# A change to a kernel

A Trainium2 kernel in raw Bass. Each change is traced through the code before it is run; then its result is given, and at the end why.

## The inputs

From the reference program:

~~~python
D_MODEL = 2048
BATCH = 1
SEQ = 256
DEPTH = 1
CONV_CH = 1024
CONV_K = 31
N_HEADS = 8
QK_NOPE = 128
QK_ROPE = 64
V_HEAD = 128
QK_HEAD = QK_NOPE + QK_ROPE
Q_LORA = 768
KV_LORA = 512
ATTN_CH = N_HEADS * V_HEAD
MIX_WIDTH = CONV_CH + ATTN_CH
IN_COLS = 2 * CONV_CH + Q_LORA + KV_LORA + QK_ROPE
ROPE_THETA = 10000.0
Q_BLOCK = 128
D_FF = ((8 * D_MODEL // 3 + 255) // 256) * 256
EPS = 1e-6
POOL_WIDTH = D_MODEL // 2
POOL_WINDOWS = (2, 4, 8, 16)
POOL_GROUP = POOL_WIDTH // len(POOL_WINDOWS)
LRU_WIDTH = D_MODEL // 2
LRU_HEADS = 8
LRU_HEAD_DIM = LRU_WIDTH // LRU_HEADS
CONV_WIDTH = 4
LRU_C = 8.0
MIX_WIDTH_2 = POOL_WIDTH + LRU_WIDTH
IN_PROJ_WIDTH = POOL_WIDTH + 2 * LRU_WIDTH
PEER_HEADS = 8
PEER_N_KEYS = 128
PEER_N_EXPERTS = PEER_N_KEYS * PEER_N_KEYS
PEER_D_KEY = 256
PEER_HALF = PEER_D_KEY // 2
PEER_TOPK = 16
PEER_CHUNK = 128
_drawn_inputs = setup_inputs
def setup_inputs(seed=0):
    out = dict(first_inputs(seed))
    for name, value in second_inputs(seed + 1).items():
        if name != "x":
            out[name + "_2"] = value
    return out
def setup_inputs(seed=0):
    import zlib
    import numpy as np
    out = dict(_drawn_inputs(seed))
    spreads = {}
    factors = {'conv_ln_b': 3.154,
     'norm1_g_2': 3.928,
     'pool_b_2': 7.617,
     'pool_scale_2': 18.987,
     'conv_b_2': 12.506,
     'gate_a_b_2': 64.0,
     'gate_x_b_2': 50.406,
     'norm2_g_2': 30.272,
     'norm_f_g_2': 7.851}
    for name, (base, spread) in spreads.items():
        noise = np.random.default_rng([zlib.crc32(name.encode()), seed]).standard_normal(out[name].shape)
        drawn = base * np.exp(spread * noise) if base else spread * noise
        out[name] = __import__('jax').numpy.asarray(drawn.astype(out[name].dtype))
    for name, factor in factors.items():
        out[name] = (out[name] * factor).astype(out[name].dtype)
    return out
~~~

## The kernel

This version passes the check below. Parts that the changes do not touch are left out, as marked.

~~~python
from contextlib import ExitStack
import numpy as np
import concourse.bass as bass
from concourse import mybir
ALU = mybir.AluOpType
ACT = mybir.ActivationFunctionType
AX = mybir.AxisListType
F32 = mybir.dt.float32
F32R = mybir.dt.float32r
I32 = mybir.dt.int32
U32 = mybir.dt.uint32
P = 128
S = 256
TT = S // P
D = 2048
DT = D // P
CONV_CH = 1024
CT = CONV_CH // P
CONV_K = 31
HEADS = 8
NOPE, ROPE, VH = 128, 64, 128
QK = NOPE + ROPE
QLT = 768 // P
KVT = 512 // P
DFF = 5632
FT = DFF // P
EPS = 1e-6
ROPE_THETA = 10000.0
SCALE = float(QK) ** -0.5
MASKED = -1e30
POOL_WINDOWS = (2, 4, 8, 16)
WMAX = max(POOL_WINDOWS)
LRU_C = 8.0
LCONV = 4
PH = 8
NKEY = 128
TOPK = 16
HSLOTS = TT * TOPK
# ... lines 39 to 45 stand in the diff
    for i in range(len(blocks) + LAG):
        for k in range(TOPK):
            if i < len(blocks):
                order.append(("u", *blocks[i], k))
            if i >= LAG:
                order.append(("v", *blocks[i - LAG], k))
    return order
def row_user(table, t, n, k):
    if table == "u":
        return "dot"
    return "sum" if t == TT - 1 and n >= PH - LAG and k % 2 == 0 else "add"
ROW_ORDER = row_order()
ROW_AT = {what: j for j, what in enumerate(ROW_ORDER)}
ROWS_ALL = 17
ROWS_AT = {0: range(2), 2: range(2, 4), 8: range(4, 6), 20: range(6, 7), 24: range(7, 9), 31: range(9, 11), 37: range(11, 13),
           43: range(13, ROWS_ALL)}
ROWS_FREE = {2: 1, 8: 2, 20: 4, 24: 5, 31: 6, 37: 7, 43: PH}
def row_buffers():
    before, uses, count, plan = {}, {}, {}, []
    ring, base = [], 0
    for j, what in enumerate(ROW_ORDER):
        if j in ROWS_AT:
            turn = (j - base) % len(ring) if ring else 0
            ring, base = [*ROWS_AT[j], *ring[turn:], *ring[:turn]], j
        b = ring[(j - base) % len(ring)]
# ... lines 71 to 74 left out
        before[b] = (user, count[user])
    return plan
ROW_PLAN = row_buffers()
RING = 4
UNIT = 2048
KU = 8
# ... lines 81 to 83 left out
def unit_plan():
# ... lines 85 to 91 left out
    for name, n, split in seq:
        unit[name], piece[name], plain[name] = len(free), n_piece, n_plain
        for _ in range(n):
            loads.append({"uq": 4}.get(name, 1) + (loads[-RING] if len(loads) >= RING else 0))
# ... lines 96 to 111 left out
PARAM_TILES = (
    (("pre_mix_norm", 16), ("q_norm", 6), ("kv_norm", 4), ("conv_b", 8), ("conv_ln_g", 8), ("conv_ln_b", 8),
# ... lines 114 to 119 left out
def param_columns():
    at, col = {}, 0
    for tile in PARAM_TILES:
        for name, rows in tile:
            at[name] = col
            col += rows
    return at, col
def build(nc, A, out):
    PC, NPARAM = param_columns()
    with ExitStack() as ctx:
# ... lines 130 to 134 left out
        for name, words in (("raw", RING * UNIT), ("whi", 4 * 1024), ("wlo", 4 * 1024), ("xhi", DT * S), ("xlo", DT * S),
                            ("res", DT * S), ("tmp", DT * S), ("mix", DT * S), ("arena", 10240), ("rest", 4736), ("spare", 960)):
# ... lines 137 to 140 left out
        raw = sb("raw", "raw", 0, [P, RING, UNIT])
        whi = sb("whi", "whi", 0, [P, 4, KU, P], F32R)
        wlo = sb("wlo", "wlo", 0, [P, 4, KU, P], F32R)
        x_split = sb("x_split", "xhi", 0, [P, DT, 2, S], F32R)
        xhi, xlo = x_split[:, :, 0, :], x_split[:, :, 1, :]
        res = sb("res", "res", 0, [P, DT, S])
        tmp = sb("tmp", "tmp", 0, [P, DT, S])
        mix = sb("mix", "mix", 0, [P, DT, S])
# ... lines 149 to 174 left out
        conv_a = sb("conv_a", "arena", 0, [P, CT, S])
        conv_u = sb("conv_u", "arena", 2048, [P, CT, CPAD + S])
        q_lat = sb("q_lat", "arena", 4336, [P, QLT, S])
        kv_lat = sb("kv_lat", "arena", 5872, [P, KVT, S])
        k_raw = sb("k_raw", "arena", 6896, [P, S])
        sig = sb("sig", "arena", 7152, [P, 2, 2, S])
        sq_ln = sb("sq_ln", "arena", 2048, [P, CT, S])
        rot = sb("rot", "arena", 7152, [P, HEADS // 2, S])
        mean_b = sb("mean_b", "arena", 8176, [P, S])
        angle = sb("angle", "arena", 8432, [P, S])
        cosT = sb("cosT", "arena", 8688, [P, S])
        sinT = sb("sinT", "arena", 8944, [P, S])
        k_pe = sb("k_pe", "arena", 9200, [P, S])
        q_nope = sb("q_nope", "wlo", 2048, [P, HEADS, S])
        q_pe = sb("q_pe", "whi", 3072, [P, HEADS // 2, S])
        k_nope = sb("k_nope", "xlo", 0, [P, HEADS, S])
        v_tok = sb("v_tok", "xlo", 2048, [P, TT, HEADS * VH])
        h_split = sb("h_split", "arena", 0, [P, HCH, 2, S], F32R)
        hhi, hlo = h_split[:, :, 0, :], h_split[:, :, 1, :]
        silu = sb("silu", "arena", 2 * HCH * S, [P, 2, S])
        hid = sb("hid", "arena", 2 * HCH * S + 2 * S, [P, 2, S])
        LPAD = LCONV - 1
        p_u = sb("p_u", "arena", 0, [P, 8, WMAX + S])
        l_x = sb("l_x", "arena", 2176, [P, 8, LPAD + S])
        l_i = sb("l_i", "arena", 2176, [P, 8, S])
        l_gelu = sb("l_gelu", "arena", 4248, [P, 8, S])
        l_xc = sb("l_xc", "arena", 6296, [P, 8, S])
        win = sb("win", "arena", 8344, [P, WMAX + S])
        win2 = sb("win2", "arena", 8616, [P, WMAX + S])
        edge = sb("edge", "arena", 8888, [P, len(POOL_WINDOWS), WMAX])
        p_d = tmp[:, 0:8, :]
        l_m = tmp[:, 8:16, :]
        l_r = mix[:, 8:16, :]
        acc = sb("acc", "arena", 0, [P, TT, D])
# ... lines 209 to 222 stand in the diff
        work = sb("work", "spare", 0, [P, 2, NKEY])
        cand = sb("cand", "spare", 256, [P, TOPK * TOPK])
        cand2 = sb("cand2", "spare", 512, [P, TOPK * TOPK])
        top_v = sb("top_v", "spare", 768, [P, 2, TOPK])
        top_i = sb("top_i", "spare", 800, [P, 2, TOPK], U32)
        top_f = sb("top_f", "spare", 832, [P, 2, TOPK])
        ctop = sb("ctop", "spare", 864, [P, TOPK])
        cpos = sb("cpos", "spare", 880, [P, TOPK], U32)
        cposi = sb("cposi", "spare", 896, [P, 2, TOPK], I32)
        cposf = sb("cposf", "spare", 928, [P, 2, TOPK])
        pl_all = ctx.enter_context(nc.psum_tensor("pl", [P, 2048], F32))
        pg_all = ctx.enter_context(nc.psum_tensor("pg", [P, 2048], F32))
        pl = [pl_all[:, n * 512:(n + 1) * 512] for n in range(4)]
        pg = [pg_all[:, n * 512:(n + 1) * 512] for n in range(4)]
        def parts(pair):
            v = pl_all[:, pair * 1024:(pair + 1) * 1024].rearrange("p (f h s) -> p f h s", f=2, h=2)
            return v[:, :, 0, :], v[:, :, 1, :]
        z_tok = pg_all
        pnorm = pg[3][:, 0:S]
        x_in = [sem(f"x_in{c}") for c in range(4)]
        x_gain = sem("x_gain")
        x_pairs = sem("x_pairs")
        freq_read = sem("freq_read")
        par_in = sem("par_in")
        pos_in = sem("pos_in")
        slot_full = [sem(f"slot_full{n}") for n in range(RING)]
# ... lines 249 to 296 left out
        z_scaled = sem("z_scaled")
# ... lines 298 to 323 left out
        out2_ready = sem("out2_ready")
        out2_added = sem("out2_added")
# ... lines 326 to 369 left out
        def col(name, t=0, n=1):
            return par[:, PC[name] + t:PC[name] + t + n]
        def conv_tap(k, c):
            return col("conv_w_lo", k * CT + c) if k < 16 else col("conv_w_hi", (k - 16) * CT + c)
        def plain(unit, *shape):
            n = int(np.prod(shape))
            v = raw[:, unit % RING, 0:n]
# ... lines 377 to 385 left out
        def _(sp):
            for c in range(4):
                sp.dma_start(res[:, 4 * c:4 * c + 4, :], A["x"][:, 4 * c:4 * c + 4, :]).then_inc(x_in[c], 16)
            sp.dma_start(par[:], A["par"]).then_inc(par_in, 16)
            def slot_free(unit, i=None, step=0):
                if unit < RING:
                    return
                split, count = FREE[unit - RING]
                s = w_lo if split else plain_used
                if i is None:
                    sp.wait_ge(s, count)
                else:
                    sp.wait_ge(s, i * step + (count - step))
            def split_unit(unit, src, k=KU):
                dst = raw[:, unit % RING, 0:k * CG].rearrange("p (k c) -> p k c", k=k)
                sp.dma_start(dst, src).then_inc(slot_full[unit % RING], 16)
            def block_of(w, k0, k, cols, c=CG):
                return w[0, k0 * P:(k0 + k) * P, cols:cols + c].rearrange("(k p) c -> p k c", p=P)
            def group(unit, w, cols):
                for half in range(2):
                    slot_free(unit + half)
                    split_unit(unit + half, block_of(w, half * KU, KU, cols))
            def groups(unit, n, parts, halves_first=False):
                for m in range(4):
                    j, half = (m % 2, m // 2) if halves_first else (m // 2, m % 2)
                    w, cols, step, k0, k = parts[j]
                    slot_free(unit + m)
                    split_unit(unit + m, block_of(w, k0 + half * k, k, cols), k)
                with sp.Fori(1, n) as i:
                    for j, (w, cols, step, k0, k) in enumerate(parts):
                        for half in range(2):
                            u = unit + 2 * j + half
                            slot_free(u + RING, i, 8)
                            src = w[0, (k0 + half * k) * P:(k0 + (half + 1) * k) * P, bass.ds(i * step + cols, CG)]
                            split_unit(u, src.rearrange("(k p) c -> p k c", p=P), k)
            for u in range(UNIT0["kraw"] + 1):
                slot_free(u)
                sp.dma_start(raw[:, u % RING, :], A["w_in"][u]).then_inc(slot_full[u % RING], 16)
                if u == 3:
                    sp.dma_start(angle[:].bitcast(I32), A["positions"].broadcast_to([P, S])).then_inc(pos_in, 16)
            for n in range(HEADS // 2):
                u = UNIT0["ukv"] + n
                c = 2 * (NOPE + VH)
                slot_free(u)
                sp.dma_start(plain(u, KVT, c), block_of(A["w_ukv"], 0, KVT, n * c, c)).then_inc(slot_full[u % RING], 16)
            for m in range(HEADS):
                u, n, half = UNIT0["uq"] + m, m // 2, m % 2
                slot_free(u)
                w = plain(u, QLT // 2, 2 * QK)
                for a in range(2):
                    for at, c, m in ((a * NOPE, 0, NOPE), (2 * NOPE + a * ROPE, NOPE, ROPE)):
                        src = block_of(A["w_uq"], half * QLT // 2, QLT // 2, (2 * n + a) * QK + c, m)
                        sp.dma_start(w[:, :, at:at + m], src).then_inc(slot_full[u % RING], 16)
            groups(UNIT0["out1"], 4, [(A["w_out"], j * CG, 2 * CG, 0, KU) for j in range(2)], True)
            for j, (t0, n) in enumerate(CHUNKS):
                groups(UNIT0[f"gu{j}"], n // 2, [(A[w], t0 * P, CG, 0, KU) for w in ("w_gate", "w_up")], j == 0)
                groups(UNIT0[f"down{j}"], 4, [(A["w_down"], a * CG, 2 * CG, t0, n // 2) for a in range(2)])
            for m in range(4):
                u = UNIT0["in2a"] + m
                slot_free(u)
                split_unit(u, block_of(A["w_in_2"], m // 2 * KU, KU, IN2_COLS[m % 2]))
            for n in range(2, 8):
                group(UNIT0["in2a"] + 2 * n, A["w_in_2"], IN2_COLS[n])
            for n, w in enumerate(("gate_a_w_2", "gate_x_w_2")):
                u = UNIT0["gates"] + n
                slot_free(u)
                sp.dma_start(plain(u, 8, P), A[w][0].rearrange("h p c -> p h c")).then_inc(slot_full[u % RING], 16)
            for n in range(8, 12):
                if n == 11:
                    u = UNIT0["pool"]
                    slot_free(u)
                    sp.dma_start(plain(u, 4, 2, 2 * P), A["pool_w_2"][0].rearrange("g (k p) c -> p g k c", p=P))\
                        .then_inc(slot_full[u % RING], 16)
                group(in2_unit(n), A["w_in_2"], IN2_COLS[n])
            groups(UNIT0["out2"], 4, [(A["w_out_2"], j * CG, 2 * CG, 0, KU) for j in range(2)])
            sp.wait_ge(lru_y, 8)
# ... lines 462 to 470 stand in the diff
                    sp.wait_ge(wq_used, 3)
                sp.dma_start(wq[m][:].rearrange("p k f c -> p (k f c)"), A["peer_wq_2"][m]).then_inc(wq_in[m], 16)
            sp.wait_ge(z_ready, TT)
            sp.dma_start(gain_d[0:1, :], A["norm_f_g_2"].rearrange("(a n) -> a n", a=1)).then_inc(gain_in, 16)
            for t in range(TT):
                for q in range(4):
                    sp.wait_ge(fin_out, 4 * t + q + 1)
                    sp.dma_start(out[0, t * P:(t + 1) * P, q * 512:(q + 1) * 512], acc[:, t, q * 512:(q + 1) * 512])\
                        .then_inc(stored, 16)
            sp.wait_ge(stored, 4 * 16 * TT)
        @block.gpsimd
        def _(pool):
            steps = [0]
            def link(ins):
                steps[0] += 1
                ins.then_inc(const_step, 1)
                pool.wait_ge(const_step, steps[0])
            nc.gpsimd.memset(ones[:], 1.0).then_inc(const_ready, 1)
            link(nc.gpsimd.memset(ident[:], 0.0))
            nc.gpsimd.affine_select(out=ident[:], in_=ident[:], compare_op=ALU.not_equal, fill=1.0, base=0,
                                    pattern=[[-1, P]], channel_multiplier=1).then_inc(const_ready, 1)
            HR = ROPE // 2
            link(nc.gpsimd.memset(rotT[:], 0.0))
            for c in range(0, P, HR):
# ... lines 495 to 512 left out
            for m, name in enumerate(ADDED):
                sq = {"post": mix, "postf": mix}.get(name)
# ... lines 515 to 550 left out
        def _(pe):
# ... lines 552 to 562 left out
            def wide_total(name):
# ... lines 564 to 568 left out
                last = sq_r[:, 1] if name == "n2" else mix[:, 14:16, :]
# ... lines 570 to 572 left out
            def squares(name, g):
# ... lines 574 to 577 left out
                mm(pnorm, ones[:], tmp[:, 2 * g, :], start=(g == 0), stop=False)
                last = mm(pnorm, ones[:], tmp[:, 2 * g + 1, :], start=False, stop=(g == 7))
                if g == 7:
                    last.then_inc(norm_sum, 1)
            def half_group(first, half, banks, xs=x_split, k=KU, i=None, step=0, arriving=None, step_of=4, apart=True, between=None):
                for f in range(2):
# ... lines 584 to 587 left out
                    for t in range(k):
                        w, x = whi[:, n % 4, t, :], half * k + t
# ... lines 590 to 599 left out
                    for t in range(k):
                        last = mm(banks[f][:, 0:S], wlo[:, n % 4, t, :], xs[:, half * k + t, 0, :], start=False,
# ... lines 602 to 609 left out
            def two_groups(piece, arriving, name, apart=True):
                for x in range(KU):
                    if x % 2 == 0:
                        pe.wait_ge(x_lo, SPLITS[arriving] + x // 2 + 1)
                    for q in range(4):
# ... lines 615 to 617 left out
                        w = whi[:, n % 4, x, :]
# ... lines 619 to 627 left out
                for q in range(4):
                    n = piece + q
                    pe.wait_ge(w_lo, n + 1)
                    for x in range(KU):
                        last = mm(pl[q][:, 0:S], wlo[:, n % 4, x, :], x_split[:, x, 0, :], start=False, stop=False,
# ... lines 633 to 644 left out
            for t in range(12):
# ... lines 646 to 649 left out
                last = mm(pnorm, ones[:], tmp[:, t if t < 10 else t + 2, :], start=(t == 0), stop=(t == 11))
# ... lines 651 to 657 left out
            norm_total(NI["kv"], tmp[:, 6:10, :])
# ... lines 659 to 661 left out
            pe.wait_ge(slot_full[u % RING], landed(u))
            pe.wait_ge(in1_ready, 14)
            for t in range(DT):
                last = mm(pl[2][:, 0:S], plain(u, DT, 2 * ROPE)[:, t, :], mix[:, t, :], start=(t == 0), stop=(t == DT - 1))
            last.then_inc(plain_used, 1)
            norm_total(NI["q"], tmp)
            def keys_values(n):
                u = UNIT0["ukv"] + n
                pe.wait_ge(slot_full[u % RING], landed(u))
# ... lines 671 to 681 left out
            def head_queries(n, half):
                u = UNIT0["uq"] + 2 * n + half
                pe.wait_ge(slot_full[u % RING], landed(u))
# ... lines 685 to 734 left out
            prob = tmp[:, 8:12, :].rearrange("p a b -> p (a b)")
            probT = tmp[:, 12:16, :].rearrange("p a b -> p (a b)")
# ... lines 737 to 810 left out
            for n in range(2):
                u = UNIT0["gates"] + n
                pe.wait_ge(slot_full[u % RING], landed(u))
# ... lines 814 to 822 left out
            pe.sem_inc(plain_used, 2)
            layer(PIECE0["in2b"], 1, in2_ready, 8, apart=False)
            pe.wait_ge(in2_ready, 11)
            group(PIECE0["in2b"] + 8, PAIRS[0], apart=False)
            u = UNIT0["pool"]
            pe.wait_ge(slot_full[u % RING], landed(u))
            pe.wait_ge(gates_ready, 16)
            w = plain(u, 4, 2, 2 * P)
            for g in range(4):
                pe.wait_ge(pool_d, 2 * (g + 1))
                if g >= 3:
                    pe.wait_ge(pool_y, 2 * (g - 2))
                for f in range(2):
                    for k in range(2):
                        last = mm(pg[g % 3][:, f * S:(f + 1) * S], w[:, g, k, f * P:(f + 1) * P], p_d[:, 2 * g + k, :],
                                  start=(k == 0), stop=(k == 1))
                last.then_inc(pool_done, 1)
            pe.wait_ge(pool_done, 4)
            pe.sem_inc(plain_used, 1)
            pe.wait_ge(in2_ready, 12)
            group(PIECE0["in2b"] + 12, PAIRS[1], apart=False)
            pe.wait_ge(out2_ready, 1)
            half_group(PIECE0["out2"], 0, PAIRS[0], arriving="out2")
            half_group(PIECE0["out2"] + 2, 1, PAIRS[0], arriving="out2")
            pe.wait_ge(out2_ready, 2)
# ... lines 848 to 854 stand in the diff
                    if half == 0 and tokens[0] == 0:
                        pe.wait_ge(wq_ready, n + 1)
                    w = wq[2 * n + half]
                    pe.wait_ge(wq_in[2 * n + half], 32 if n else 16)
                    for t in range(KU):
                        for f in range(2):
                            first = half == 0 and t == 0 and f == 0 and tokens[0] == 0
                            last = mm(bank[:, f * S + cols:f * S + cols + width], w[:, t, f, :],
                                      mix[:, half * KU + t, cols:cols + width], start=first,
                                      stop=(half == 1 and t == KU - 1), skip_group_check=True)
                    if half == 1:
                        last.then_inc(done, 1)
            def peer_scores(n, tokens=range(TT)):
                if n == 0 and tokens[0] == 0:
                    pe.wait_ge(q0_ready, 1)
                else:
                    pe.wait_ge(wq_ready, n + 3)
                if n >= 2:
                    pe.wait_ge(sc_ready, 2 * (n - 1))
                for t in tokens:
                    for half in range(2):
                        m = 2 * t + half
                        last = mm(pl[2 + n % 2][:, m * P:(m + 1) * P], qh[:, n % 2, half, t * P:(t + 1) * P],
                                  keysT[:, half * PH + n, :], start=True, stop=True)
                last.then_inc(sc_done, 1)
            def token_rows(t):
                pe.wait_ge(norm_inv, NI["n2"] + 1)
                for m in range(4 * t, 4 * t + 4):
                    f4 = m % 4
                    if m == 4:
                        pe.wait_ge(rstd_tok, 1)
                    elif m == 5:
                        pe.wait_ge(sc_ready, 1)
                    elif m >= 6:
                        pe.wait_ge(tok_r, m - 1)
                    bank = pg[f4] if t == 0 else pl[3 - m % 2]
                    for f in range(4):
                        last = nc.tensor.transpose(bank[:, f * P:(f + 1) * P],
# ... lines 893 to 898 stand in the diff
            for t in range(TT):
                last = nc.tensor.transpose(pl[3][:, t * P:(t + 1) * P], rstd[:, t * P:(t + 1) * P], ident[:])
            last.then_inc(rstd_T, 1)
            token_rows(0)
            token_rows(1)
            queries(0, tokens=(1,))
            queries(1)
            pe.wait_ge(tok_r, 8)
            peer_scores(0, (1,))
            peer_scores(1)
            for n in range(2, PH):
                queries(n)
                if n > 2:
                    peer_scores(n - 1)
            peer_scores(PH - 1)
            def add_row(t, n, k):
                b, use, at, _ = ROW_PLAN[ROW_AT["v", t, n, k]]
                pe.wait_ge(diag_ready, at)
                pe.wait_ge(row_full[b], 16 * use)
                final = t == 1 and (n, k) == (PH - 1, TOPK - 1)
                before_final = t == 1 and (n, k) == (PH - 1, TOPK - 3)
                for q in (0, 1, 2) if final else (3, 0, 1, 2):
                    last = mm(pl[q], diag[:, (at - 1) % 4, :], row[b][:, q * 512:(q + 1) * 512],
                              start=(t == 1 and n == 0 and k == 0),
                              stop=(final or t == 0 and (n, k) == (PH - 1, TOPK - 1) or before_final and q == 3),
# ... lines 924 to 941 left out
            for n in range(PH):
                if n == PH - LAG + 1:
# ... lines 944 to 948 left out
        def _(act):
            activation = nc.scalar.activation
            def copy(o, i):
                return nc.scalar.activation(o, i, ACT.Copy)
# ... lines 953 to 966 left out
            def weights_hi(unit, piece, k=KU, i=None, step=0, halves=(0, 1), after=None, parts=(0, 1)):
                for half in halves:
                    u = unit + half
                    act.wait_ge(slot_full[u % RING], landed(u) if i is None else i * (2 * step) + landed(u))
                    w = raw[:, u % RING, 0:k * CG].rearrange("p (k f c) -> p k f c", k=k, f=2)
                    for f in parts:
                        n = piece + 2 * half + f
                        if after:
                            act.wait_ge(hi_used, after)
                        elif n >= 4:
                            act.wait_ge(piece_used, n - 3 if i is None else i * step + (n - 3))
                        copy(whi[:, n % 4, 0:k, :], w[:, :, f, :]).then_inc(w_hi, 1)
            def input_hi(ready, gain, unit, piece, after):
                def square(t):
                    activation(tmp[:, t:t + 2, :], res[:, t:t + 2, :], ACT.Square).then_inc(norm_sq, 1)
                for t in range(0, DT, 2):
                    if t >= 12:
                        weights_hi(unit, piece, halves=(0,), after=after, parts=(t // 2 - 6,))
                    act.wait_ge(ready, t // 2 + 1)
                    activation(xhi[:, t, :], res[:, t, :], ACT.Copy, scale=col(gain, t))
                    activation(xhi[:, t + 1, :], res[:, t + 1, :], ACT.Copy, scale=col(gain, t + 1)).then_inc(x_hi, 1)
                    if t < 12:
                        square(t)
                weights_hi(unit, piece, halves=(1,), after=after, parts=(0,))
                square(12)
                square(14)
                weights_hi(unit, piece, halves=(1,), after=after, parts=(1,))
            for c in range(4):
# ... lines 995 to 1000 stand in the diff
                act.wait_ge(norm_out, t + 2)
                copy(xhi[:, t:t + 2, :], mix[:, t:t + 2, :]).then_inc(x_hi, 1)
                if t == 6:
                    weights_hi(UNIT0["in1"], PIECE0["in1"], halves=(0,), parts=(1,))
            weights_hi(UNIT0["in1"], PIECE0["in1"], halves=(1,))
            def in1_out(g):
                act.wait_ge(piece_used, PIECE0["in1"] + 4 * (g + 1))
                a, b = PAIRS[g % 2]
                if g < 8:
                    j = g // 2
                    if g % 2 == 0:
                        dst, fn = conv_a[:, 2 * j:2 * j + 2, :], ACT.Copy
                    else:
                        dst, fn = sig[:, j % 2], ACT.Sigmoid
                        if j >= 2:
                            act.wait_ge(u_ready, j - 1)
                else:
                    j = g - 8
                    dst, fn = (kv_lat[:, 2 * j:2 * j + 2, :] if j < 2 else q_lat[:, 2 * j - 4:2 * j - 2, :]), ACT.Copy
                activation(dst[:, 0, :], a[:, 0:S], fn)
                activation(dst[:, 1, :], b[:, 0:S], fn).then_inc(in1_ready, 1)
            PAIRS = (pl[0:2], pl[2:4])
            for g in range(1, len(IN1_COLS)):
                weights_hi(UNIT0["in1"] + 2 * g, PIECE0["in1"] + 4 * g)
# ... lines 1025 to 1028 left out
                if g == 10:
                    act.wait_ge(in1_ready, 12)
                    norm_squares(NI["kv"], kv_lat, tmp[:, 6:10, :])
                if g == 11:
# ... lines 1033 to 1035 left out
                    activation(cosT[:], cosT[:], ACT.Sin, bias=halfpi[:], scale=-1.0).then_inc(trig_ready, 1)
# ... lines 1037 to 1039 left out
            norm_squares(NI["q"], q_lat, tmp)
# ... lines 1041 to 1058 left out
            score = tmp[:, 0:4, :].rearrange("p a b -> p (a b)")
            prob = tmp[:, 8:12, :].rearrange("p a b -> p (a b)")
            probT = tmp[:, 12:16, :].rearrange("p a b -> p (a b)")
# ... lines 1062 to 1076 left out
            def outputs(hd):
                act.wait_ge(o_done, hd + 1)
                copy(mix[:, 8 + hd, :], pg[1 + hd % 2][:, 0:S]).then_inc(o_ready, 1)
            def conv_out(tiles):
                for c in tiles:
                    activation(mix[:, c, :], conv_a[:, c, :], ACT.Silu, bias=col("conv_ln_b", c)).then_inc(conv_silu, 1)
            def out1_hi(t):
                copy(xhi[:, t:t + 2, :], mix[:, t:t + 2, :]).then_inc(x_hi, 1)
# ... lines 1085 to 1098 left out
            norm_squares(NI["conv"], mix, conv_a)
# ... lines 1100 to 1105 left out
            activation(sq_ln[:, 0:4, :], mix[:, 8:12, :], ACT.Square).then_inc(norm_sq, 1)
# ... lines 1107 to 1125 left out
            activation(sq_ln[:, 4:8, :], mix[:, 12:16, :], ACT.Square).then_inc(norm_sq, 1)
            weights_hi(u + 2, pc + 4, halves=(0,))
            norm_root(NI["attn"])
            for t in range(8, DT, 2):
# ... lines 1130 to 1132 left out
            def gains(a, name, norm, g, i=None):
                done = sq_count(NI[norm], g)
                act.wait_ge(norm_sq, done if i is None else i * 2 + done)
                for f in range(2):
                    t = 2 * g + f
                    if i is None:
                        d, gain = a[:, t, :], col(name, t)
# ... lines 1140 to 1142 left out
                    last = activation(d, d, ACT.Copy, scale=gain)
# ... lines 1144 to 1161 left out
            layer("out1", 4, out1_copied, out1_ready, tmp, mix, lambda: weights_hi(UNIT0["gu0"], PIECE0["gu0"], halves=(0,)))
# ... lines 1163 to 1166 left out
            for c, (t0, n) in enumerate(CHUNKS):
# ... lines 1168 to 1192 left out
                def down_squares(g, i=None):
# ... lines 1194 to 1196 left out
                    activation(two_tiles(mix, g, i), two_tiles(tmp, g, i), ACT.Square).then_inc(norm_sq, 1)
                    gains(tmp, "post_ffn_norm", "postf", g, i)
# ... lines 1199 to 1212 left out
            activation(small[:, 0:8], small[:, 0:8], ACT.Exp, scale=-1.0).then_inc(lam_exp, 1)
# ... lines 1214 to 1223 left out
            for hd in range(8):
# ... lines 1225 to 1227 left out
                activation(l_r[:, hd, :], pg[hd % 3][:, 0:S], ACT.Sigmoid, bias=col("gate_a_b_2", hd)).then_inc(gates_ready, 1)
                activation(l_i[:, hd, :], pg[hd % 3][:, S:2 * S], ACT.Sigmoid, bias=col("gate_x_b_2", hd)).then_inc(gates_ready, 1)
# ... lines 1230 to 1233 left out
            for hd in range(8):
                activation(l_m[:, hd, :], l_r[:, hd, :], ACT.Tanh, scale=small[:, 16 + hd:17 + hd]).then_inc(decay, 1)
            act.wait_ge(decay, 8)
            for hd in range(8):
                activation(l_r[:, hd, :], l_r[:, hd, :], ACT.Exp, scale=small[:, 8 + hd:9 + hd]).then_inc(decay, 1)
# ... lines 1239 to 1247 left out
            for t in range(0, DT, 4):
                act.wait_ge(*((pool_y, t + 4) if t < 8 else (lru_y, t - 4)))
                copy(xhi[:, t:t + 4, :], mix[:, t:t + 4, :]).then_inc(x_hi, 1)
# ... lines 1251 to 1253 left out
            def query_squares(g, i=None):
                act.wait_ge(z_scaled, g + 1 if i is None else i * 2 + (g + 1))
# ... lines 1256 to 1258 left out
                activation(sq_r[:, g % 2], two_tiles(res, g, i), ACT.Square).then_inc(norm_sq, 1)
# ... lines 1260 to 1285 left out
            def gate_exp(t, n):
                act.wait_ge(sel_max, t * PH + n + 1)
                at = t * HROWS + n * TOPK
                g = gate[:, at:at + TOPK]
                activation(g, g, ACT.Exp, scale=small[:, 56 + t:57 + t]).then_inc(sel_exp, 1)
            def gelu_dots(pair):
                act.wait_ge(dot_done, (pair + 1) * 2 * TOPK)
                d = dots[:, pair * 2 * TOPK:(pair + 1) * 2 * TOPK]
                activation(d, d, ACT.Gelu_apprx_tanh).then_inc(act_ready, 1)
            def weight_matrix(t, n, k):
                at = ROW_PLAN[ROW_AT["v", t, n, k]][2]
                if k <= 1:
                    act.wait_ge(weight_ready, t * PH // 2 + n // 2 + 1)
                if at > 4:
                    act.wait_ge(row_added, at - 4)
                c = t * HROWS + n * TOPK + k
                activation(diag[:, (at - 1) % 4, :], ident[:], ACT.Copy, scale=dots[:, c:c + 1]).then_inc(diag_ready, 1)
            def final_root(t):
                act.wait_ge(fin_inv, t + 1)
                activation(small[:, 36 + t:37 + t], small[:, 34 + t:35 + t], ACT.Sqrt).then_inc(fin_rstd, 1)
            query_copy(0, (0,), q0_done, q0_ready)
            score_copy(0, (0,))
            act.wait_ge(rstd_T, 1)
            copy(small[:, 56:56 + TT], pl[3][:, 0:TT * P].rearrange("p (t c) -> p t c", t=TT)[:, :, 0]).then_inc(rstd_tok, 1)
            for m in range(8):
                act.wait_ge(tok_T, m + 1)
                t, f4 = m // 4, m % 4
                copy(acc[:, t, f4 * 512:(f4 + 1) * 512], pg[f4] if t == 0 else pl[3 - m % 2]).then_inc(tok_r, 1)
            query_copy(0, (1,))
            query_copy(1)
            score_copy(0, (1,))
            score_copy(1)
            query_copy(2)
            for n in range(3, PH):
                query_copy(n)
# ... lines 1321 to 1335 stand in the diff
                t, n = divmod(i - LAG, PH)
# ... lines 1337 to 1343 stand in the diff
            for m, q in enumerate((3, 0, 1, 2)):
                act.wait_ge(y_ready, m + 2)
                activation(pl[q], acc[:, 1, q * 512:(q + 1) * 512], ACT.Square, accum_out=small[:, 40 + q:41 + q])\
                    .then_inc(fin_sq, 1)
            final_root(1)
        @block.vector
        def _(dve):
            V = nc.vector
            steps = [0]
            def link(ins):
                steps[0] += 1
                ins.then_inc(dve_step, 1)
                dve.wait_ge(dve_step, steps[0])
            def norm_inverse(n, d):
                dve.wait_ge(norm_sum, n + 1)
                link(V.tensor_scalar(meansq[:], pnorm, 1.0 / d, EPS, ALU.mult, ALU.add))
                if n:
                    dve.wait_ge(norm_rstd, n)
                V.reciprocal(invms[:], meansq[:]).then_inc(norm_inv, 1)
            def norm_scale(n, d):
                norm_inverse(n, d)
                dve.wait_ge(norm_rstd, n + 1)
            def norm_finish(n, src, gain, dst, d):
                norm_scale(n, d)
                for t in range(NORMS[n][1]):
                    V.scalar_tensor_tensor(dst[:, t, :], src[:, t, :], col(gain, t), rstd[:], ALU.mult, ALU.mult)\
                        .then_inc(norm_out, 1)
            def weights_lo(unit, piece, k=KU, i=None, step=0, between=None, halves=(0, 1), early=False, parts=(0, 1)):
                for half in halves:
                    u = unit + half
                    w = raw[:, u % RING, 0:k * CG].rearrange("p (k f c) -> p k f c", k=k, f=2)
                    for f in parts:
                        n = piece + 2 * half + f
                        dve.wait_ge(w_hi, n + 1 if i is None else i * step + (n + 1))
                        if early:
                            dve.wait_ge(piece_used, n - 3)
                        V.tensor_tensor(wlo[:, n % 4, 0:k, :], w[:, :, f, :], whi[:, n % 4, 0:k, :].bitcast(F32), ALU.subtract)\
                            .then_inc(w_lo, 1)
                        if between:
                            between()
            def input_lo(name, src, tiles=range(0, DT, 4)):
                for t in tiles:
                    dve.wait_ge(x_hi, SPLITS[name] + t // 4 + 1)
                    V.tensor_tensor(xlo[:, t:t + 4, :], src[:, t:t + 4, :], xhi[:, t:t + 4, :].bitcast(F32), ALU.subtract)\
                        .then_inc(x_lo, 1)
            TURN = 2 * np.pi
            T1 = 6.28125
            T2 = float(np.float32(np.round((TURN - T1) * 2.0 ** 21) / 2.0 ** 21))
            T3 = float(np.float32(TURN - T1 - T2))
            MAGIC = 1.5 * 2.0 ** 23
            a_ = angle[:]
            s_ = sinT[:]
            c_ = cosT[:]
            for s, n in ((out2_ready, 2), (wq_ready, 2), (in2_ready, 2), (down_ready, 2), (in1_ready, 2), (out1_ready, 2),
                         (gate_scaled, 1), (mul_ready, 1), (hid_lo, 1)):
                dve.sem_inc(s, n)
            V.memset(conv_u[:, :, 0:CPAD], 0.0)
            for c in (2, 3):
                dve.wait_ge(norm_sq, c + 1)
# ... lines 1403 to 1415 stand in the diff
                        .then_inc(norm_out, 2)
                if t:
                    f = slice(t - 2, t)
                    dve.wait_ge(x_hi, SPLITS["in1"] + t // 2)
                    V.tensor_tensor(xlo[:, f, :], mix[:, f, :], xhi[:, f, :].bitcast(F32), ALU.subtract).then_inc(x_lo, 1)
                if t in (8, 12):
                    weights_lo(UNIT0["in1"], PIECE0["in1"], halves=(0,), parts=(t // 4 - 2,))
            weights_lo(UNIT0["in1"], PIECE0["in1"], halves=(1,))
            taps = []
            n_taps = [0]
            def add_taps(n):
                for k, c in taps[n_taps[0]:n_taps[0] + n]:
                    u = conv_u[:, c, k:k + S]
                    if k == 0:
                        ins = V.tensor_scalar(conv_a[:, c, :], u, conv_tap(0, c), col("conv_b", c), ALU.mult, ALU.add)
                    else:
                        dve.wait_ge(conv_step, n_taps[0] - 1)
                        ins = V.scalar_tensor_tensor(conv_a[:, c, :], u, conv_tap(k, c), conv_a[:, c, :], ALU.mult, ALU.add)
                    ins.then_inc(conv_step, 1)
                    n_taps[0] += 1
            def trig():
                dve.wait_ge(pos_in, 16)
                dve.wait_ge(freq_read, 1)
                link(V.tensor_copy(c_, a_.bitcast(I32)))
                link(V.tensor_scalar(a_, c_, small[:, 32:33], None, ALU.mult))
# ... lines 1441 to 1481 left out
            score = tmp[:, 0:4, :].rearrange("p a b -> p (a b)")
            prob = tmp[:, 8:12, :].rearrange("p a b -> p (a b)")
# ... lines 1484 to 1507 left out
            def finish(n, src, gain):
                dve.wait_ge(norm_rstd, n + 1)
                for t in range(CT):
                    V.scalar_tensor_tensor(src[:, t, :], src[:, t, :], col(gain, t), rstd[:], ALU.mult, ALU.mult).then_inc(norm_out, 1)
            def out1_lo(t):
                dve.wait_ge(x_hi, SPLITS["out1"] + t // 2 + 1)
                V.tensor_tensor(xlo[:, t:t + 2, :], mix[:, t:t + 2, :], xhi[:, t:t + 2, :].bitcast(F32), ALU.subtract)\
# ... lines 1515 to 1532 left out
            finish(NI["conv"], mix, "conv_out_norm")
# ... lines 1534 to 1547 left out
            for t in range(8, DT + 2, 2):
                if t < DT:
                    for f in (t, t + 1):
                        V.scalar_tensor_tensor(mix[:, f, :], mix[:, f, :], col("attn_out_norm", f - 8), rstd[:], ALU.mult, ALU.mult)\
# ... lines 1552 to 1571 left out
            def residual(n, ready, next_gain, name, unit, piece, turn):
                dve.wait_ge(gained, 8 * turn)
                norm_scale(n, D)
                for k in range(9):
                    if k < 8:
                        f = slice(2 * k, 2 * k + 2)
                        V.tensor_tensor(tmp[:, f, :], tmp[:, f, :], rstd[:].unsqueeze(1).broadcast_to([P, 2, S]), ALU.mult)\
                            .then_inc(norm_out, 2)
                        dve.wait_ge(norm_out, tiles_before(n) + 2 * k + 2)
                        V.tensor_tensor(res[:, f, :], res[:, f, :], tmp[:, f, :], ALU.add).then_inc(ready, 1)
                    if k == 8:
                        weights_lo(unit + 2, piece + 4, halves=(0,), early=True, parts=(0,))
                    if k:
                        dve.wait_ge(x_hi, SPLITS[name] + k)
                        for t in (2 * k - 2, 2 * k - 1):
                            last = V.scalar_tensor_tensor(xlo[:, t, :], res[:, t, :], col(next_gain, t), xhi[:, t, :].bitcast(F32),
# ... lines 1588 to 1591 left out
            layer("out1", 4, out1_copied, out1_ready, tmp)
# ... lines 1593 to 1595 left out
            for c, (t0, n) in enumerate(CHUNKS):
# ... lines 1597 to 1628 left out
                if c == 0:
                    norm_scale(NI["ffn"], D)
# ... lines 1631 to 1641 left out
                def down_out(g, i=None):
                    dve.wait_ge(piece_used, pd + 4 * (g + 1) if i is None else i * 8 + (pd + 4 * (g + 1)))
                    d = two_tiles(tmp, g, i)
# ... lines 1645 to 1662 left out
            lam = col("lru_lambda_2", 0, 8)
# ... lines 1664 to 1681 left out
            norm_scale(NI["n1"], D)
# ... lines 1683 to 1699 left out
            def short_conv(c):
                dve.wait_ge(in2_ready, 2 + c // 2 + 1)
                for k in range(LCONV):
                    src, wk = l_x[:, c, k:k + S], col("conv_w_2", k * 8 + c)
                    if k == 0:
                        ins = V.tensor_scalar(l_xc[:, c, :], src, wk, col("conv_b_2", c), ALU.mult, ALU.add)
# ... lines 1706 to 1746 left out
            for g in range(4):
                dve.wait_ge(pool_done, g + 1)
                for f in range(2):
                    t = 2 * g + f
                    V.tensor_scalar(mix[:, t, :], pg[g % 3][:, f * S:(f + 1) * S], col("pool_b_2", t), col("pool_scale_2", t),
# ... lines 1752 to 1756 left out
            for q in range(2):
                input_lo("out2", mix, (4 * q,))
                for hd in range(4 * q, 4 * q + 4):
                    if hd % 2 == 0:
                        dve.wait_ge(gelu_ready, hd // 2 + 1)
                    V.tensor_tensor(mix[:, 8 + hd, :], l_xc[:, hd, :], l_gelu[:, hd, :], ALU.mult).then_inc(lru_y, 1)
            input_lo("out2", mix, (8, 12))
# ... lines 1764 to 1766 left out
            def out2_out(g, i=None):
                dve.wait_ge(piece_used, pc + 4 * (g + 1) if i is None else i * 8 + (pc + 4 * (g + 1)))
                r = two_tiles(res, g, i)
# ... lines 1770 to 1776 left out
                V.tensor_tensor(two_tiles(mix, g, i), two_tiles(res, g, i), gains.unsqueeze(2).broadcast_to([P, 2, S]), ALU.mult)\
                    .then_inc(z_scaled, 1)
# ... lines 1779 to 1786 left out
            norm_scale(NI["n2"], D)
# ... lines 1788 to 1859 left out
            def final_scale(t):
                link(V.tensor_scalar(small[:, 34 + t:35 + t], small[:, 32 + t:33 + t], 1.0 / D, EPS, ALU.mult, ALU.add))
# ... lines 1862 to 1902 left out
            for i in range(2 * PH):
# ... lines 1904 to 1910 left out
                for k in range(TOPK):
# ... lines 1912 to 1918 left out
                    if i == PH + LAG and k == 4:
# ... lines 1920 to 1923 left out
            for n in range(PH - LAG, PH):
# ... lines 1925 to 1927 left out
                if n == PH - LAG + 1:
# ... lines 1929 to 1932 left out
            dve.wait_ge(row_summed, LAG * TOPK // 2)
            V.scalar_tensor_tensor(acc[:, 1, c], row[b][:, c], dots[:, 2 * HROWS - 1:2 * HROWS], acc[:, 1, c], ALU.mult, ALU.add)\
                .then_inc(row_summed, 1)
            dve.wait_ge(row_summed, LAG * TOPK // 2 + 1)
# ... lines 1937 to 1947 left out
def laid_out(inputs):
# ... lines 1949 to 1951 left out
    a["x"] = a["x"][0].T.reshape(DT, P, S).transpose(1, 0, 2)
# ... lines 1953 to 1955 left out
    units = [block(w, half * KU, KU, c, CG).reshape(P, UNIT) for c in IN1_COLS for half in range(2)]
    k = block(w, 0, DT, 2 * CONV_CH + (QLT + KVT) * P, ROPE)
    units.append(np.concatenate([k, k], 2).reshape(P, UNIT))
    a["w_in"] = np.stack(units)
    w = a["peer_wq_2"][0]
    a["peer_wq_2"] = np.stack([block(w, m % 2 * KU, KU, m // 2 * CG, CG).reshape(P, UNIT) for m in range(2 * PH)])
    a["peer_keys_2"] = np.concatenate([a[name][0].transpose(2, 0, 1) for name in ("peer_keys1_2", "peer_keys2_2")], 1)
    return a
def kernel(**inputs):
# ... lines 1965 to 1973 left out
    out = nc.dram_tensor("out", (1, S, D), F32, kind="ExternalOutput").ap()
# ... lines 1975 to 1977 left out
~~~

## The check

Each version is built for the chip and then run in the instruction-level simulator with its race detector on. The run must end, and the outputs must be finite and agree with the reference within bounds. A version can fail by a data race, a semaphore race, a deadlock, NaN or inf, wrong values, a read of memory that it has not written, or a refusal by the build. The simulator fills memory that was never written with NaN and refuses most reads of bytes that still belong to an earlier tile.

## Change 1, to the kernel above

~~~diff
--- before.py
+++ after.py
@@ -39,7 +39,7 @@
 SLOTS = PH * HSLOTS
 NEG = -3.0e38
 HROWS = PH * TOPK
-LAG = 3
+LAG = 2
 def row_order():
     blocks = [(t, n) for t in range(TT) for n in range(PH)]
     order = []
@@ -209,14 +209,14 @@
         keysT = sb("keysT", "tmp", 0, [P, 2 * PH, NKEY])
         gain_d = sb("gain_d", "arena", TT * D + 2 * PH * NKEY, [P, D])
         W0 = UNIT0["out2"] + 16
-        homes = [("res", 0), ("res", D)] + [("raw", (W0 + m) % RING * UNIT) for m in range(4)]
-        homes += [("whi", 0), ("whi", D), ("wlo", 0), ("xlo", 0), ("xlo", D), ("wlo", D), ("tmp", D)]
-        homes += [("arena", 2 * D), ("arena", 4 * D), ("mix", 0), ("mix", D)]
+        ring = [("raw", (W0 + m) % RING * UNIT) for m in range(4)]
+        homes = [("res", 0), ("res", D), ("tmp", D), ("arena", 2 * D), ("arena", 4 * D), ring[0]]
+        homes += [("whi", 0), ("whi", D), ("wlo", 0), ("xlo", 0), ("xlo", D), ("wlo", D), ring[1]]
+        homes += [ring[2], ring[3], ("mix", 0), ("mix", D)]
         row = [sb(f"row{n}", region, start, [P, D]) for n, (region, start) in enumerate(homes)]
         diag = sb("diag", "rest", sq_sum_at, [P, 4, P])
-        wq_homes = [("raw", (W0 + m) % RING * UNIT) for m in range(4)]
-        wq_homes += [("tmp", D), ("arena", 2 * D), ("arena", 4 * D), ("whi", 0), ("whi", D), ("wlo", 0)]
-        wq_homes += [("xlo", 0), ("xlo", D), ("wlo", D), *wq_homes[4:7]]
+        wq_homes = [("tmp", D), ("arena", 2 * D), ("arena", 4 * D), *ring, ("whi", 0), ("whi", D), ("wlo", 0)]
+        wq_homes += [("xlo", 0), ("xlo", D), ("wlo", D), *ring[1:]]
         wq = [sb(f"wq{m}", region, start, [P, KU, 2, P]) for m, (region, start) in enumerate(wq_homes)]
         qh = sq_r
         sc = [sb(f"sc{t}", "xhi", t * 2 * PH * NKEY, [P, PH, 2, NKEY]) for t in range(TT)]
@@ -462,9 +462,9 @@
             sp.dma_start(gain_d[:], A["norm2_g_2"].broadcast_to([P, D])).then_inc(zgain_in, 16)
             sp.wait_ge(pool_done, 4)
             sp.dma_start(keysT[:], A["peer_keys_2"]).then_inc(keys_in, 16)
-            for m in (4, 5, 6, 0, 1, 2, 3, 7, 8, 9, 10, 11, 12, 13, 14):
-                if m < 4:
-                    slot_free(W0 + m)
+            for m in range(15):
+                if 3 <= m < 7:
+                    slot_free(W0 + m - 3)
                 elif m == 7:
                     sp.wait_ge(piece_used, PIECE0["out2"] + 32)
                 elif m >= 13:
@@ -848,7 +848,7 @@
             group(PIECE0["out2"] + 4, PAIRS[1])
             layer(PIECE0["out2"], 4, out2_ready, first=1)
             pe.wait_ge(keys_in, 16)
-            pe.wait_ge(z_scaled, 8)
+            pe.wait_ge(z_scaled, 4)
             def queries(n, halves=(0, 1), tokens=range(TT), done=wq_used):
                 bank, cols, width = pl[n % 2], tokens[0] * P, len(tokens) * P
                 for half in halves:
@@ -893,6 +893,7 @@
                                                    res[:, f4 * 4 + f, t * P:(t + 1) * P], ident[:])
                     last.then_inc(tok_T, 1)
             queries(0, (0,), (0,), q0_done)
+            pe.wait_ge(z_scaled, 8)
             wide_total("n2")
             queries(0, (1,), (0,), q0_done)
             peer_scores(0, (0,))
@@ -995,6 +996,8 @@
                 act.wait_ge(x_in[c], 16)
                 activation(tmp[:, 4 * c:4 * c + 4, :], res[:, 4 * c:4 * c + 4, :], ACT.Square).then_inc(norm_sq, 1)
             act.wait_ge(par_in, 16)
+            for f in range(8, DT):
+                activation(mix[:, f, :], res[:, f, :], ACT.Copy, scale=col("pre_mix_norm", f)).then_inc(x_gain, 1)
             weights_hi(UNIT0["in1"], PIECE0["in1"], halves=(0,), parts=(0,))
             norm_root(NI["x"])
             for t in range(0, DT, 2):
@@ -1321,15 +1324,19 @@
                 if n == 3:
                     late_query_weights(15)
                 score_copy(n - 1)
+                if n == 5:
+                    gate_exp(0, 0)
+                    gate_exp(0, 1)
+                if n == 6:
+                    gelu_dots(0)
             score_copy(PH - 1)
-            gate_exp(0, 0)
             for i in range(2 * PH + LAG):
                 if i == PH + LAG:
                     act.wait_ge(row_added, HROWS)
                     copy(acc[:, 0, :], pl_all[:]).then_inc(y_ready, 1)
                     act.wait_ge(y_ready, 1)
                     activation(pl_all[:], acc[:, 0, :], ACT.Square, accum_out=small[:, 32:33]).then_inc(fin_sq, 1)
-                if i % 2 == 0 and 2 <= i <= 2 * PH:
+                if i % 2 == 0 and 4 <= i <= 2 * PH:
                     gelu_dots(i // 2 - 1)
                 if i == 2 * PH:
                     activation(small[:, 60:61], halfpi[:], ACT.Sqrt)
@@ -1337,7 +1344,7 @@
                 for k in range(TOPK):
                     if i >= LAG and row_user("v", t, n, k) == "add":
                         weight_matrix(t, n, k)
-                    if k == 9 and i + 1 < 2 * PH:
+                    if k == 9 and 2 <= i + 1 < 2 * PH:
                         gate_exp(*divmod(i + 1, PH))
                     if k == 7 and i == PH + LAG:
                         final_root(0)
@@ -1403,13 +1410,13 @@
                 a = 4 * c
                 V.tensor_tensor(tmp[:, a:a + 2, :], tmp[:, a:a + 2, :], tmp[:, a + 2:a + 4, :], ALU.add).then_inc(x_pairs, 1)
             dve.wait_ge(par_in, 16)
-            for c in range(4):
+            for c in range(2):
                 f = slice(4 * c, 4 * c + 4)
                 dve.wait_ge(x_in[c], 16)
                 V.tensor_tensor(mix[:, f, :], res[:, f, :], col("pre_mix_norm", 4 * c, 4).unsqueeze(2).broadcast_to([P, 4, S]), ALU.mult)\
                     .then_inc(x_gain, 1)
             norm_scale(NI["x"], D)
-            dve.wait_ge(x_gain, 4)
+            dve.wait_ge(x_gain, 10)
             for t in range(0, DT + 2, 2):
                 if t < DT:
                     V.tensor_tensor(mix[:, t:t + 2, :], mix[:, t:t + 2, :], rstd[:].unsqueeze(1).broadcast_to([P, 2, S]), ALU.mult)\
~~~

### Trace

1. Hunks in order.
 - `LAG` 3→2: row order, `row_user`, lagged loops.
 - `homes` and `wq_homes` permuted over tmp, arena, raw, whi, wlo, xlo.
 - The SP weight-load loop renumbered to match.
 - PE: `z_scaled` 8→4 before the first query matmuls, with `pe.wait_ge(z_scaled, 8)` added after them (bank pl[0], buffer mix).
 - ACT gains tiles 8..15 of mix; DVE keeps 0..7; `x_gain` goes 4→10.
 - ACT: `gate_exp(0, 0)`, `gate_exp(0, 1)` and `gelu_dots(0)` move into the query loop, and the later loops skip them.

2. `x_gain`. Could a wait be met by the wrong mixture? ACT makes 8 increments and DVE 2, so 10 is the total of those printed. `dve.wait_ge(x_gain, 10)` needs every one. ACT reads res after waiting `x_in[c]` for all four c, and reads par after `act.wait_ge(par_in, 16)`. A per-partition column as scale of a Copy is the form already used in `input_hi`. The DVE in-place multiply of mix comes after the wait at 10, which closes it.

3. Weight homes, by number. New wq: 0 tmp D, 1 arena 2D, 2 arena 4D, 3..6 ring0..3, 7 whi 0, 8 whi D, 9 wlo 0, 10 and 11 xlo, 12 wlo D, 13..15 ring1..3; sixteen in all.
 - Loads m = 0, 1, 2 go where old 4, 5, 6 went, first in the SP order and after the same waits.
 - m = 3..6 wait `slot_free(W0 + m - 3)`, and wq[m] is `ring[m - 3]`: W0+0..W0+3, matching.
 - m = 13 and 14 overwrite wq 4 and 5, both of query n = 2; `sp.wait_ge(wq_used, 3)` covers that.
 - m = 15 overwrites wq 6, of query 3, inside the unprinted `late_query_weights`; the old wq 15 also overwrote wq 6.

4. Row homes against `ROWS_FREE`.
 - j=2 needs count 1: rows 2, 3 are wq 0, 1.
 - j=8 needs 2: rows 4, 5 are wq 2, 3.
 - j=20 needs 4: row 6 is wq 7.
 - j=24 needs 5: rows 7, 8 are wq 8, 9.
 - j=31 needs 6: rows 9, 10 are wq 10, 11.
 - j=37 needs 7: row 11 is wq 12, row 12 is ring1, last used by wq 13.
 - j=43 needs 8: rows 13, 14 are wq 14, 15, and rows 15, 16 are mix.
 Query n uses wq 2n and 2n+1, so each threshold equals the last reader's count. The permutation is consistent.

5. `LAG = 2`. Block i=2 is the first with v rows, so `weight_matrix(0, 0, 0)` waits `weight_ready` 1, which needs `gelu_dots(0)`, now issued earlier. At i=4, `gelu_dots(1)` precedes the v rows of block 2. At i=16, `gelu_dots(7)` precedes those of block 14. The sums cover n = 6, 7 with even k; the final entries k=15 and k=13 are odd and stay "add". The `row_summed` thresholds follow LAG. The DVE loop bodies are left out.

6. Could `gelu_dots(0)` at n==6 block ACT for ever? It needs `dot_done` 32, so rows j=0..31. Row j=31 needs `wq_used` 6. ACT has already run `query_copy(6)`, and `queries(5)` precedes `queries(6)` on PE. With the preload of 2, `wq_ready` 6 appears to need only the copies through n=3. The gates for blocks 0 and 1 are issued at n==5. A cycle would need DVE to wait for `sel_exp` of block 2 before finishing the dots of block 1; those lines are not printed, so no cycle is shown.

7. PE's early query: is mix ready? `queries(0, (0,), (0,), q0_done)` reads tiles 0..7 for tokens 0..127. Four `z_scaled` increments cover `two_tiles(mix, g)` for g = 0..3, which are tiles 0..7. The data operand is ready. Half 1 reads tiles 8..15 after the added wait at 8.

8. Is its destination free? The same call writes `bank = pl[n % 2]`, so pl[0], columns 0:128 with `start=True` and columns 256:384. In `half_group(PIECE0["out2"], 0, PAIRS[0], ...)` group 0 uses pl[0] and pl[1], and group 1 uses `PAIRS[1]`. Alternating, group 6 is again in pl[0:2] and group 7 in pl[2:4]. DVE's `out2_out(g)` waits `piece_used` of the group and then raises `z_scaled`, so by that wait it is what consumes the PSUM result. With the old wait at 8, all eight groups were evacuated before pl[0] was rewritten. At 4, only groups 0..3 are known to be out.

9. Does another wait order out2_out(6) before that write?
 - The `out2_ready` waits are 1 for group 0 and 2 for group 1, with a DVE preload of 2. By that pattern group 7 waits for 8, which means group 5 evacuated, not group 6.
 - `pe.wait_ge(wq_ready, n + 1)` is `wq_ready` 1, already met by the preload `(wq_ready, 2)`.
 - `wq_in[0]` and `keys_in` are early DMAs.
 - `w_lo` of group 7 would order it only if DVE runs out2_out(6) before the last `weights_lo` of group 7. That last piece already waits, through `w_hi`, for group 6's pieces to be used, so a pipelined order puts the weights first and the evacuation after. The DVE loop is not printed.
 No printed line closes this.

10. What would follow? PE runs group 7 and then the query, while DVE may still owe reads of pl[0] for group 6. The Trainium skill's PSUM page says a TensorE write and a VectorE read on one bank and quadrant must be guarded by semaphore; program order on PE says nothing about DVE. On a late DVE the residual would take query sums. The added wait at 8 stands after these matmuls, too late to help them.

11. Remaining uses of pl. `queries(0, (1,), (0,))` follows the wait at 8. `wide_total` follows it too, so pnorm is treated as before. Scores go to pl[2] and pl[3] after `q0_ready`. These close.

12. Weighing. The weight and row permutation and the gain split close by count. The moved gelu rests on unseen DVE order. The exposed access is the query matmul into pl[0] against the DVE read of group 6, whose only printed guard was the wait lowered from 8 to 4. The forecast is a data race on PSUM, with doubt because an unprinted DVE order could still close it. If it passes, that access is the riskiest, and the line closing it would be the out2 weight/evacuation order on DVE.

Verdict before the run: it fails with a data race (chance of passing: 43 in 100).

### Result

The version failed with a data race.

~~~text
PsumBankConflict: PSUM bank conflict (core 0): PE WRITE(pl) and the earlier DVE READ(pl) both use PSUM bank 0, partitions 0-31, and nothing orders them: the earlier instruction is DVE instruction #1369 and engine PE is only synchronized with DVE instructions through #1367.
Prior Instruction I-13198 : DVE TensorTensor wait:S[out2_added]>=R[DVE_tmp_13195] out=[dt.float32@res_53_set:R[DVE_tmp_13193][[4096, 128], [1, 512]]] in=[dt.float32@res_53_set:R[DVE_tmp_13193][[4096, 128], [1, 512]], dt.float32@pl_set+256:[[2048, 128], [512, 2], [1, 256]]] op=AluOpType.add  update:S[out2_ready]++1
Current Instruction I-6818 :  PE Matmult wait:S[wq_in00]>=16 out=[dt.float32@pl_set:[[2048, 128], [1, 128]]] in=[dt.float32@mix_55_set:[[4096, 128], [1, 128]], dt.float32@wq0_122_set:[[2048, 128], [1, 128]]] start_tensor_calc=True stop_tensor_calc=False tile_size=(128, 128) tile_position=(0, 0) 
~~~

## Trying a fix

Steps 8 and 9 found this fault. The message's PE Matmult is the first one of `queries(0, (0,), (0,), q0_done)`, into bank 0; DVE #1369 is the `out2_ready` TensorTensor reading `pl_set+256`, group 6's sums. A repair must order group 6's evacuation before `pl[0]` is rewritten.

~~~diff
--- before.py
+++ after.py
@@ -849,5 +849,5 @@
             layer(PIECE0["out2"], 4, out2_ready, first=1)
             pe.wait_ge(keys_in, 16)
-            pe.wait_ge(z_scaled, 4)
+            pe.wait_ge(z_scaled, 7)
             def queries(n, halves=(0, 1), tokens=range(TT), done=wq_used):
                 bank, cols, width = pl[n % 2], tokens[0] * P, len(tokens) * P
~~~

The seventh `z_scaled` comes from the multiply that reads group 6's `res` tiles, which the reported DVE instruction writes, so its PSUM read is then over. Group 7 uses `pl[2]` and `pl[3]`, untouched by this query, and the wait at 8 still guards the rest. The count is reachable, as DVE raises 8. What remains is a hidden second fault: the moved `gelu_dots(0)` now precedes `gate_exp(0, 2)`, and the DVE order there is not printed. Chance of passing: 84 in 100.

The patched version passed the check.

The run confirms that the wait at 7 closes the conflict, and the check found no second fault; the patched version was not run on a chip. It cures the fault and keeps the rest of the change. The query now waits for group 6's evacuation, which the bank requires, and also for group 6's scaling; it may still overlap the evacuation and scaling of group 7. That the read belongs to group 6 was inferred, since the DVE loop is left out.

## Why change 1 failed

The rule is the Trainium skill's PSUM page: guard by bank and quadrant, since different columns still collide. Before the change `pe.wait_ge(z_scaled, 8)` served two purposes, the operand in mix and the emptying of `pl[0]`; a count of 4 serves only the first. On a chip, two accesses that overlap can raise an error and give wrong reads. If the query's write comes before the DVE read, query sums in columns 256:384 are read as group 6's result. Not run on a chip.

The trace in hindsight. The forecast was right. Step 9 decided it, by going through the `out2_ready`, `wq_ready`, `wq_in` and `keys_in` waits and finding none that covers group 6. With the preload of 2, `out2_ready` 8 covers only groups 0 to 5, which recounts correctly. Step 8 named the bank and the pair of engines. Step 9's `w_lo` argument and step 6's order of dots and gates rested on left-out DVE lines. The message settles the first: no such order existed. The patched version keeps the moved `gelu_dots(0)`, the row and weight permutation and the split gain, so those doubts are settled for this simulator run only.

To carry over. When a wait is lowered so that a matmul can start as soon as its operand is ready, check separately that some wait still orders every earlier access by another engine to the PSUM bank and quadrants it writes.
